# A change to a kernel

A Trainium2 kernel in raw Bass. Each change is traced through the code before it is run; then its result is given, and at the end why.

## The inputs

From the reference program:

~~~python
D_MODEL = 1024
BATCH = 1
SEQ = 1024
DEPTH = 1
CHUNK = 64
Q_BLOCK = 128
N_MIXERS = 3
SB_HEADS = 16
SB_HEAD_DIM = D_MODEL // SB_HEADS
CONV_WIDTH = 3
ML_HEADS = 8
ML_QK_DIM = D_MODEL // (2 * ML_HEADS)
ML_V_DIM = D_MODEL // ML_HEADS
ML_QK_WIDTH = ML_HEADS * ML_QK_DIM
ML_IN_WIDTH = 2 * ML_QK_WIDTH + 2 * D_MODEL + 2 * ML_HEADS
D_FF = ((8 * D_MODEL + 3 * 256 - 1) // (3 * 256)) * 256
N_SB = (DEPTH + 2) // N_MIXERS
N_GC = (DEPTH + 1) // N_MIXERS
N_ML = DEPTH // N_MIXERS
RMS_EPS = 1e-6
kernel_name = "hybrid_stickbreak_conv_mlstm_encoder"
_drawn_inputs = setup_inputs
def setup_inputs(seed: int = 0) -> dict:
    key = jax.random.key(seed)
    ks = jax.random.split(key, 20)
    f32 = jnp.float32
    def dense(k, shape):
        return jax.random.normal(k, shape, f32) * (shape[-2] ** -0.5)
    def gain(k):
        return 1.0 + 0.05 * jax.random.normal(k, (DEPTH, D_MODEL), f32)
    return {
        "x": jax.random.normal(ks[0], (BATCH, SEQ, D_MODEL), f32),
        "ln_mix_pre": gain(ks[1]),
        "ln_mix_post": gain(ks[2]),
        "ln_ffn_pre": gain(ks[3]),
        "ln_ffn_post": gain(ks[4]),
        "sb_w_qkv": dense(ks[5], (N_SB, D_MODEL, 3 * D_MODEL)),
        "sb_w_o": dense(ks[6], (N_SB, D_MODEL, D_MODEL)),
        "gc_w_in": dense(ks[7], (N_GC, D_MODEL, 3 * D_MODEL)),
        "gc_conv_w": jax.random.normal(ks[8], (N_GC, CONV_WIDTH, D_MODEL), f32) * (CONV_WIDTH ** -0.5),
        "gc_conv_b": 0.02 * jax.random.normal(ks[9], (N_GC, D_MODEL), f32),
        "gc_w_out": dense(ks[10], (N_GC, D_MODEL, D_MODEL)),
        "ml_w_in": dense(ks[11], (N_ML, D_MODEL, ML_IN_WIDTH)),
        "ml_b_i": 0.1 * jax.random.normal(ks[12], (N_ML, ML_HEADS), f32),
        "ml_b_f": 3.0 + 0.5 * jax.random.normal(ks[13], (N_ML, ML_HEADS), f32),
        "ml_w_out": dense(ks[14], (N_ML, D_MODEL, D_MODEL)),
        "ffn_w_gu": dense(ks[15], (DEPTH, D_MODEL, 2 * D_FF)),
        "ffn_w_down": dense(ks[16], (DEPTH, D_FF, D_MODEL)),
    }
def setup_inputs(seed=0):
    import zlib
    import numpy as np
    out = dict(_drawn_inputs(seed))
    spreads = {}
    factors = {}
    for name, (base, spread) in spreads.items():
        noise = np.random.default_rng([zlib.crc32(name.encode()), seed]).standard_normal(out[name].shape)
        drawn = base * np.exp(spread * noise) if base else spread * noise
        out[name] = __import__('jax').numpy.asarray(drawn.astype(out[name].dtype))
    for name, factor in factors.items():
        out[name] = (out[name] * factor).astype(out[name].dtype)
    return out
~~~

## The kernel

This version passes the check below. Parts that the changes do not touch are left out, as marked.

~~~python
from contextlib import ExitStack
import concourse.bass as bass
from concourse import mybir
F32 = mybir.dt.float32
F32R = mybir.dt.float32r
ALU = mybir.AluOpType
ACT = mybir.ActivationFunctionType
P = 128
D = 1024
SEQ = 1024
KT = D // P
NT = SEQ // P
HALF = 512
HD = 64
PAIRS = D // (2 * HD)
D_FF = ((8 * D + 3 * 256 - 1) // (3 * 256)) * 256
NF = D_FF // P
NG = NF // 2
Z_SCALE = HD ** -0.5
EPS = 1e-6
UNITS1 = 4 * PAIRS
RING = 4
UNITS = UNITS1 + 3 * NF
SLOTS = 20
GROUP = 5
ROWS = {"X": (0, 1, 6, 7), "Y": (2, 3, 4, 5)}
GROUPS = [(0, "X"), (1, "X"), (0, "Y"), (1, "Y")]
GROUP_W = 18 * P
Z_COLS = [(0, 512), (512, 1024), (1024, 1536), (1536, 1920), (1920, 2304)]
def width(r):
    return SEQ - P * r
ROW_OFF = {x: [sum(width(r) for r in rows[:k]) for k in range(4)] for x, rows in ROWS.items()}
ROW_END = {x: [ROW_OFF[x][k] + width(r) for k, r in enumerate(rows)] for x, rows in ROWS.items()}
Q_POS = {r: 4 * c + k for c, x in enumerate("XY") for k, r in enumerate(ROWS[x])}
def z_parts(x, c):
    c0, c1 = Z_COLS[c]
    parts = []
    for k, r in enumerate(ROWS[x]):
        a, e = max(c0, ROW_OFF[x][k]), min(c1, ROW_END[x][k])
        if a < e:
            parts.append((r, P * r + a - ROW_OFF[x][k], P * r + e - ROW_OFF[x][k], a, e))
    return parts
def last_chunk(x, k):
    return next(c for c, (_, c1) in enumerate(Z_COLS) if c1 >= ROW_END[x][k])
def stay_end(x, c):
    return Z_COLS[c][1] - (1 if Z_COLS[c][1] in ROW_END[x] else 0)
def rows_under(x, end):
    return sum(off < end for off in ROW_OFF[x])
T_CHUNKS = {"X": [(0, (0, 1)), (0, (2, 3)), (0, (4, 5)), (0, (6, 7)), (2, (6, 7))],
            "Y": [(0, (2, 3)), (0, (4, 5)), (0, (6, 7)), (2, (4, 5)), (2, (6, 7))]}
def t_blocks(x, c):
    k, js = T_CHUNKS[x][c]
    out, at = [], 0
    for j in js:
        ks = [m for m in (k, k + 1) if ROWS[x][m] <= j]
        out.append((j, ks, at))
        at += P * len(ks)
    return out, at
ROW_WORK = {"X": {2: [("scan", 0)], 3: [("mul", 0)], 4: [("scan", 1)], 5: [("mul", 1), ("scan", 2)],
                  6: [("scan", 3), ("mul", 2), ("mul", 3)]},
            "Y": {2: [("scan", 0)], 3: [("scan", 1), ("mul", 0)], 4: [("scan", 2), ("mul", 1)],
                  5: [("scan", 3), ("mul", 2)], 6: [("mul", 3)]}}
def row_work(s, first, tail):
    n, c = divmod(s, GROUP)
    if c < 2:
        if n == 0 and first or tail and n > 0:
            return []
        return [(n - 1, kind, k) for kind, k in ROW_WORK[GROUPS[n - 1][1]].get(c + GROUP, [])]
    return [] if tail else [(n, kind, k) for kind, k in ROW_WORK[GROUPS[n][1]].get(c, [])]
T_LAG = 7
AV_LAG = 2
T_PER_STEP = SLOTS + 2
T_START = 2 * NT
V_SLOT = {6: 0, 9: 1}
def t_slot(s):
    at = (s - T_LAG) % SLOTS
    n = s + sum(v < s for v in V_SLOT)
    if s not in V_SLOT:
        return [(n, "a", at)]
    if V_SLOT[s] == 0:
        return [(n, "a", at), (n + 1, "v", 0)]
    return [(n, "v", 1), (n + 1, "a", at)]
def t_index(p, n):
    return T_START - T_LAG + T_PER_STEP * p + n
def a_number(t_slot_of_step, s):
    return t_slot_of_step + s - T_LAG
ACC_OFF = {"v": 0, "k": 2, "q": 4}
UNIT_OFF = {"v": 0, "k": 1, "q": 2}
SPLIT_SLOT = {1: "v", 8: "k", 14: "q"}
VT_SLOT = {5: 0, 8: 1}
K_SLOT, Q_SLOT = {10: 0, 14: 1}, 17
WO_SPLIT = {s: j for j, s in enumerate((8, 9, 10, 12, 13, 15, 16, 18))}
PARTS_UPTO = [12 * (s // 5) + (0, 2, 4, 7, 9)[s % 5] for s in range(SLOTS + 1)]
def acc_base(p):
    return 4 if isinstance(p, int) and p == 0 else 10 + 6 * (p - 1)
def unit_base(p):
    return 2 if isinstance(p, int) and p == 0 else 5 + 3 * (p - 1)
def step_units(p, kind):
    return acc_base(p) + ACC_OFF[kind], unit_base(p) + UNIT_OFF[kind]
def unit_parity(par, first, kind):
    return UNIT_OFF[kind] % 2 if first else (UNIT_OFF[kind] + par) % 2
def fill_parts(s):
    parts = [("vkq"[n // 16], n % 16 // 8, n % 8) for n in range(PARTS_UPTO[s], PARTS_UPTO[s + 1])]
    return parts[:1], parts[1:]
ACC_END = acc_base(PAIRS - 1) + 2
WO_UNIT = unit_base(PAIRS - 1) + 1
T_TRANS = T_START + T_PER_STEP * PAIRS
T_END = T_TRANS + 2 * NT
O_SLOT = {19: 0, 9: 1}
TAIL_SLOTS = 10
WO_TAIL = {s: [(n // 16, n % 16 // 8, n % 8) for n in range(4 * (s - 1), 4 * s)] for s in range(1, 9)}
Z_ALL = SLOTS * PAIRS
FIRST_ACC = [("k", 0), ("q", 1), ("k", 1), ("q", 0)]
FIRST_PARTS = {3: [(0, range(0, 2))], 4: [(0, range(2, KT))], 6: [(1, range(0, 5))],
               7: [(1, range(5, KT))],
               NT: [(2, range(KT)), (3, range(KT))]}
FIRST_TILES = [4, 6, 8, 8]
def square_index(kind, t, c=0):
    return NT + 3 * t + (2 if kind == "x2" else c)
def unit_row(n):
    if n >= WO_UNIT:
        j = n - WO_UNIT
        return n if n >= UNITS1 or j == PAIRS - 1 else 6 + 4 * j
    if n < 5:
        return n
    p, kind = divmod(n - 5, 3)
    return 5 + 4 * p + (0, 2, 3)[kind]
def ring(m):
    return (0, 2, 1)[m % 3]
def encoder_layer(nc, x, g_mix_pre, g_mix_post, g_ffn_pre, g_ffn_post, units, out):
    ctx = ExitStack()
    with ctx:
        def sem(name):
            return ctx.enter_context(nc.semaphore(name))
        def alloc(stack, name, shape, dt=F32):
            return stack.enter_context(nc.sbuf_tensor(name, shape, dt))
        hnT_hi = alloc(ctx, "hnT_hi", [P, KT, SEQ], F32R)
        hnT_lo = alloc(ctx, "hnT_lo", [P, KT, SEQ], F32R)
        acc = alloc(ctx, "acc", [P, NT, D])
# ... lines 140 to 148 left out
        mhalf = alloc(ctx, "mhalf", [P, 1])
        with ExitStack() as one:
            A = alloc(one, "A", [P, 2, GROUP_W])
            with ExitStack() as qk:
                q_hi2 = alloc(qk, "q_hi2", [P, 2, SEQ], F32R)
                q_lo2 = alloc(qk, "q_lo2", [P, 2, SEQ], F32R)
                k_a = alloc(qk, "k_a", [P, 2, SEQ], F32R)
                k_b = alloc(qk, "k_b", [P, 2, SEQ], F32R)
                vT = alloc(qk, "vT", [P, HALF])
                V = alloc(qk, "V", [P, NT, 2, 3, HD], F32R)
                stay = alloc(qk, "stay", [P, GROUP_W + 4])
                AT_hi = alloc(qk, "AT_hi", [P, 2, HALF], F32R)
                AT_lo = alloc(qk, "AT_lo", [P, 2, HALF], F32R)
            with ExitStack() as tr:
                o_hi_t = alloc(tr, "o_hi_t", [P, 2, PAIRS, P], F32R)
                o_lo_t = alloc(tr, "o_lo_t", [P, 2, PAIRS, P], F32R)
                g_post_t = alloc(tr, "g_post_t", [P, D])
                x_in = alloc(tr, "x_in", [P, 2, D])
                hn_t = alloc(tr, "hn_t", [P, RING, D])
# ... lines 168 to 182 left out
        bank = [ctx.enter_context(nc.psum_tensor(f"bank{n}", [P, HALF], F32)) for n in range(8)]
        ACCB = bank[0:2]
        ZB = bank[2:4]
        TB = bank[4:6]
        OB = bank[6:8]
        FIRST_ACC_B = ACCB + OB
        GATEB, UPB = ZB, OB
        YB = ACCB + TB
        MIXB = ACCB + ZB
        FIRST_GATE_B = [ZB[0], ACCB[0], ZB[1], ACCB[1]]
        def x2(t, c=None):
            ks = slice(0, PAIRS) if c is None else slice(4 * c, 4 * c + 4)
            return acc[:, ks, t * P:(t + 1) * P]
        def blocks(ap):
            return ap.rearrange("p (k c) -> p k c", c=P)
        def token_half(ap, kind, c):
            if kind == "q":
                return ap.rearrange("p (g n) -> p g n", n=2 * P)[:, 0:4:3, :] if c == 0 else ap[:, 2 * P:6 * P]
            return ap[:, c * HALF:(c + 1) * HALF]
        OWN = [slice(0, HD), slice(HD, P)]
        OTHER = [OWN[1], OWN[0]]
        def k_tile(h, par):
            return k_b[:, par, :] if h else k_a[:, par, :]
        w_hi = [w_hi01[:, 0, :], w_hi01[:, 1, :], w_hi2[:, :], hnT_hi[:, 0, :]]
        w_lo = [w_lo01[:, 0, :], w_lo01[:, 1, :], w_lo2[:, :], hnT_lo[:, 0, :]]
        LAST_SLOT = 3
        x_tile = [sem(f"x_tile{t}") for t in range(NT)]
        raw_in = [sem("raw_in0"), sem("raw_in1")]
        gain_in = sem("gain_in")
        gain2_in = sem("gain2_in")
        gain3_in = sem("gain3_in")
# ... lines 214 to 216 left out
        zeros = sem("zeros")
# ... lines 218 to 229 left out
        t_lo = sem("t_lo")
        acc_full = sem("acc_full")
        acc_hi = sem("acc_hi")
        acc_free = sem("acc_free")
        z_full = sem("z_full")
        sig_done = sem("sig_done")
        scan_done = sem("scan_done")
        row_done = sem("row_done")
        av_done = sem("av_done")
        o_done = sem("o_done")
        o_hi = sem("o_hi")
        o_lo = sem("o_lo")
        gate_full = sem("gate_full")
        up_full = sem("up_full")
        sg_ready = sem("sg_ready")
        silu_ready = sem("silu_ready")
        prod_ready = sem("prod_ready")
        h_hi_ready = sem("h_hi_ready")
        h_ready = sem("h_ready")
# ... lines 249 to 259 left out
        def _(sp):
            for t in range(4):
                sp.dma_start(acc[:, t, :], x_tiles[:, t, :]).then_inc(x_tile[t], 16)
            sp.dma_start(raw[:, 0, :], units[0]).then_inc(raw_in[0], 16)
            for t in range(4, NT):
                sp.dma_start(acc[:, t, :], x_tiles[:, t, :]).then_inc(x_tile[t], 16)
            sp.dma_start(raw[:, 1, :], units[1]).then_inc(raw_in[1], 16)
            for n in range(2, UNITS1):
# ... lines 268 to 283 left out
        def _(act):
            def split_hi(n, slot, raw_slot, count):
                act.wait_ge(raw_in[raw_slot], count)
                nc.scalar.activation(w_hi[slot], raw[:, raw_slot, :], ACT.Copy).then_inc(w_hi_ready, 1)
            def raw_count(n, parity):
                return 16 * (n // 2 + 1) if isinstance(n, int) else 8 * (n - parity) + 16
            def t_hi_copy(index, out_ap, in_ap):
                act.wait_ge(t_full, index + 1)
                nc.scalar.activation(out_ap, in_ap, ACT.Copy).then_inc(t_hi, 1)
            act.dma_start(g_pre_s[:, :], g_mix_pre.partition_broadcast(P)).then_inc(gain_in, 16)
            def start_hi(t):
                for half in range(2):
                    n = 2 * t + half
                    t_hi_copy(n, hnT_hi[:, 4 * half:4 * half + 4, t * P:(t + 1) * P],
                              TB[n % 2][:, :].rearrange("p (k c) -> p k c", k=4))
# ... lines 299 to 311 left out
            start_hi(NT - 1)
            def qk_hi(index, kind, par, c, src):
                act.wait_ge(acc_full, index + 1)
                cols = slice(c * HALF, (c + 1) * HALF)
                for h in range(2):
                    dst = q_hi2[:, h, :] if kind == "q" else k_tile(h, par)
                    copy = nc.scalar.activation(dst[OWN[h], cols], src[OWN[h], :], ACT.Copy)
                    if kind == "q":
                        copy = nc.scalar.activation(dst[OTHER[h], cols], src[OWN[h], :], ACT.Copy)
                copy.then_inc(acc_hi, 1)
# ... lines 322 to 325 left out
            def split_next(p, par, first, kind):
                index, n = step_units(p, kind)
                slot = 1 - unit_parity(par, first, kind)
                act.wait_ge(acc_full, index)
                split_hi(n + 1, slot, slot, raw_count(n + 1, slot))
            def split_wo(j):
                n = WO_UNIT + j
                act.wait_ge(acc_full, ACC_END)
                act.wait_ge(raw_in[n % 2], 16 * (n // 2 + 1))
                nc.scalar.activation(hnT_hi[:, j, :], raw[:, n % 2, :], ACT.Copy).then_inc(w_hi_ready, 1)
            def o_copy(p, half_q):
                act.wait_ge(av_done, SLOTS * p + (SLOTS if half_q else SLOTS // 2))
                o_p = acc[:, p, :] if isinstance(p, int) else acc[:, bass.ds(p, 1), :].rearrange("q a n -> q (a n)")
                if half_q:
                    nc.scalar.activation(o_p[:, 2 * P:6 * P], OB[1][:, :], ACT.Copy).then_inc(o_done, 1)
                else:
                    nc.scalar.activation(o_p.rearrange("q (g n) -> q g n", n=2 * P)[:, 0:4:3, :],
                                         OB[0][:, :].rearrange("q (g n) -> q g n", n=2 * P),
                                         ACT.Copy).then_inc(o_done, 1)
            def o_hi_copy(t):
                act.wait_ge(o_done, 2 * PAIRS - (1 if t in ROWS["X"] else 0))
                if t >= 2:
                    act.wait_ge(mix_full, 2 * t - 2)
                nc.scalar.activation(o_hi_t[:, t % 2, :, :], acc[:, :, t * P:(t + 1) * P], ACT.Copy).then_inc(o_hi, 1)
            def step(p, par, first=False, proj=True, slots=SLOTS):
                tail = slots < SLOTS
                for s in range(slots):
                    if s in VT_SLOT and not tail:
                        c = VT_SLOT[s]
                        act.wait_ge(acc_full, acc_base(p) + c + 1)
                        act.wait_ge(acc_free, acc_base(p) + c)
                        nc.scalar.activation(vT[:, :], ACCB[c][:, :],
                                             ACT.Copy).then_inc(acc_free, 1)
                    for n, kind, at in t_slot(s):
                        g = t_index(p, n)
                        if kind == "v" and not tail:
                            if not first:
                                act.wait_ge(av_done, SLOTS * p - (4 if at == 0 else 0))
                            t_hi_copy(g, V[:, 4 * at:4 * at + 4, 0, 0:3:2, :],
                                      TB[(n - T_LAG) % 2][:, :].rearrange("p (k h c) -> p k h c", k=4, h=2))
                        elif kind == "a" and not (first and s < T_LAG) and not (tail and s >= T_LAG):
                            a = a_number(SLOTS * p, s)
                            if not (isinstance(a, int) and a < 2):
                                act.wait_ge(av_done, a - 1)
                            _, w = t_blocks(GROUPS[at // GROUP][1], at % GROUP)
                            t_hi_copy(g, AT_hi[:, (s - T_LAG) % 2, 0:w], TB[(n - T_LAG) % 2][:, 0:w])
                    if not tail:
                        n, c = divmod(s, GROUP)
                        x, before = GROUPS[n][1], GROUPS[n - 1][1]
                        z = SLOTS * p + s
                        c0, c1 = Z_COLS[c]
                        e1 = stay_end(x, c)
                        if not (first and n == 0):
                            act.wait_ge(row_done, 16 * p + 4 * (n - 1) + rows_under(before, e1 + 1))
                        act.wait_ge(z_full, z + 1)
                        nc.scalar.activation(A[:, n % 2, c0:c1], ZB[s % 2][:, 0:c1 - c0],
                                             ACT.Sigmoid, scale=Z_SCALE)
                        nc.scalar.activation(stay[:, 1 + c0:1 + e1], ZB[s % 2][:, 0:e1 - c0],
                                             ACT.Sigmoid, scale=-Z_SCALE).then_inc(sig_done, 1)
                    if s == 0 and not first and not tail:
                        qk_hi(acc_base(p) - 1, "q", par, 1, ACCB[1])
                    if proj and s in K_SLOT and not tail:
                        qk_hi(step_units(p, "k")[0] + K_SLOT[s], "k", 1 - par, K_SLOT[s], ACCB[K_SLOT[s]])
                    if proj and s == Q_SLOT and not tail:
                        qk_hi(step_units(p, "q")[0], "q", 1 - par, 0, ACCB[0])
                    if O_SLOT.get(s) == 0 and not tail:
                        o_copy(p, 0)
                    if O_SLOT.get(s) == 1 and not first:
                        o_copy(p - 1, 1)
                    if proj and s in SPLIT_SLOT:
                        split_next(p, par, first, SPLIT_SLOT[s])
                    if not proj and not tail and s in WO_SPLIT:
                        split_wo(WO_SPLIT[s])
                    if tail and s in (0, 3):
                        o_hi_copy(s // 3)
            step(0, 0, first=True)
            with act.Fori(0, PAIRS // 2 - 1) as i:
                for u in range(2):
                    step(2 * i + 1 + u, (1 + u) % 2)
            step(PAIRS - 1, 1, proj=False)
            def split_at(m, waits):
                for s, v in waits:
                    act.wait_ge(s, v)
                split_hi(UNITS1 + m, ring(m), m % 2, 16 * ((UNITS1 + m) // 2 + 1))
# ... lines 410 to 414 left out
            step(PAIRS, 0, proj=False, slots=TAIL_SLOTS)
            act.wait_ge(av_done, Z_ALL)
            act.dma_start(g_ffn_t[:, :], g_ffn_pre.partition_broadcast(P)).then_inc(gain2_in, 16)
            for t in range(NT):
# ... lines 419 to 439 left out
            def ffn_chunk(g, e, par, c):
                n = 4 * g + 2 * e + c
                act.wait_ge(up_full, n + 1)
                if not (isinstance(n, int) and n < 2):
                    act.wait_ge(h_ready, n - 1)
                gate_b = FIRST_GATE_B[2 * e + c] if isinstance(g, int) and g == 0 else GATEB[c]
                nc.scalar.activation(sg[:, c, :], gate_b[:, :], ACT.Sigmoid).then_inc(sg_ready, 1)
                act.wait_ge(prod_ready, n + 1)
                nc.scalar.activation(h_hi[:, par, e, c * HALF:(c + 1) * HALF], sg[:, c, :],
                                     ACT.Copy).then_inc(h_hi_ready, 1)
            ffn_chunk(0, 0, 0, 0)
            split_at(3, [(gate_full, 3)])
# ... lines 452 to 457 left out
                def split(off, s, count):
                    act.wait_ge(s, count)
                    n = UNITS1 + base + off
                    rp = off % 2
                    rc = 16 * (n // 2 + 1) if isinstance(n, int) else 8 * (n - rp) + 16
                    split_hi(n, ring(m_mod + off), rp, rc)
# ... lines 464 to 486 left out
        def _(pool):
# ... lines 488 to 496 left out
            def split_lo(n, slot, raw_slot):
                pool.wait_ge(w_hi_ready, n + 1)
                nc.gpsimd.tensor_tensor(w_lo[slot], raw[:, raw_slot, :], w_hi[slot].bitcast(F32),
                                        ALU.subtract).then_inc(w_ready, 1)
            def inverse_rms(col, count):
                nc.gpsimd.tensor_scalar(ms[:, col:col + 1], ss[:, col:col + 1], 1.0 / D, EPS,
                                        ALU.mult, ALU.add).then_inc(ms_done, 1)
                pool.wait_ge(ms_done, count + 1)
                nc.gpsimd.tensor_tensor(rstd[:, col:col + 1], ms[:, col:col + 1], mhalf[:, :],
                                        ALU.pow).then_inc(rstd_done, 1)
# ... lines 507 to 512 left out
            split_lo(2, 0, 0)
            def step(p, par, first=False, proj=True):
                for s in range(SLOTS):
                    if proj and s in SPLIT_SLOT:
                        kind = SPLIT_SLOT[s]
                        slot = 1 - unit_parity(par, first, kind)
                        split_lo(step_units(p, kind)[1] + 1, slot, slot)
                    if not proj and s in WO_SPLIT:
                        j = WO_SPLIT[s]
                        n = WO_UNIT + j
                        pool.wait_ge(w_hi_ready, n + 1)
                        nc.gpsimd.tensor_tensor(hnT_lo[:, j, :], raw[:, n % 2, :], hnT_hi[:, j, :].bitcast(F32),
                                                ALU.subtract).then_inc(w_ready, 1)
# ... lines 526 to 531 left out
            for t in range(NT):
                pool.wait_ge(sq_done, square_index("mix", t, 1) + 1)
                nc.gpsimd.tensor_tensor(ss[:, NT + t:NT + t + 1], ss_mix[:, 2 * t:2 * t + 1],
                                        ss_mix[:, 2 * t + 1:2 * t + 2], ALU.add).then_inc(mix_sum, 1)
                pool.wait_ge(mix_sum, t + 1)
                inverse_rms(NT + t, NT + 2 * t)
                pool.wait_ge(mix_scaled, 2 * t + 2)
                pool.wait_ge(x_again[t % 2], 16 * (t // 2 + 1))
                nc.gpsimd.tensor_tensor(x2(t), x2(t), blocks(x_in[:, t % 2, :]), ALU.add).then_inc(x2_ready, 1)
                pool.wait_ge(sq_done, square_index("x2", t) + 1)
                inverse_rms(2 * NT + t, NT + 2 * t + 1)
                if t in (1, 2):
                    split_lo(UNITS1 + t, ring(t), t % 2)
            def h_lo_chunk(g, e, par, c):
                n = 4 * g + 2 * e + c
                pool.wait_ge(h_hi_ready, n + 1)
                cols = slice(c * HALF, (c + 1) * HALF)
                nc.gpsimd.tensor_tensor(h_lo[:, par, e, cols], sg[:, c, :], h_hi[:, par, e, cols].bitcast(F32),
                                        ALU.subtract).then_inc(h_ready, 1)
# ... lines 551 to 571 left out
            for t in range(NT):
                pool.wait_ge(ysq_done, 2 * t + 2)
                nc.gpsimd.tensor_tensor(ss[:, 3 * NT + t:3 * NT + t + 1], ss[:, 2 * t:2 * t + 1],
                                        ss[:, 2 * t + 1:2 * t + 2], ALU.add).then_inc(ms_done, 1)
                pool.wait_ge(ms_done, 3 * NT + 2 * t + 1)
                nc.gpsimd.tensor_scalar(ms[:, t:t + 1], ss[:, 3 * NT + t:3 * NT + t + 1], 1.0 / D, EPS,
                                        ALU.mult, ALU.add).then_inc(ms_done, 1)
                pool.wait_ge(ms_done, 3 * NT + 2 * t + 2)
                nc.gpsimd.tensor_tensor(rstd[:, t:t + 1], ms[:, t:t + 1], mhalf[:, :],
                                        ALU.pow).then_inc(rstd_done, 1)
                if t % 2:
                    pool.wait_ge(y_scaled, t)
                    nc.gpsimd.tensor_tensor(blocks(y[:, t - 1, :]), blocks(y[:, t - 1, :]), x2(t - 1),
                                            ALU.add).then_inc(even_out, 1)
        @block.vector
        def _(dve):
            def t_lo_sub(index, out_ap, in_ap, hi_ap):
                dve.wait_ge(t_hi, index + 1)
                nc.vector.tensor_tensor(out_ap, in_ap, hi_ap.bitcast(F32), ALU.subtract).then_inc(t_lo, 1)
            def norm_lo(index, t, half):
                ks, cols = slice(4 * half, 4 * half + 4), slice(t * P, (t + 1) * P)
                t_lo_sub(index, hnT_lo[:, ks, cols], TB[index % 2][:, :].rearrange("p (k c) -> p k c", k=4),
                         hnT_hi[:, ks, cols])
            nc.vector.memset(V[:, :, :, 1, :].bitcast(F32), 0.0).then_inc(zeros, 1)
            nc.vector.memset(stay[:, :], 0.0).then_inc(zeros, 1)
            for h in range(2):
                nc.vector.memset(q_lo2[OTHER[h], h, :].bitcast(F32), 0.0).then_inc(zeros, 1)
            dve.wait_ge(consts, 5)
            dve.wait_ge(gain_in, 16)
            for t in range(NT + 1):
                if t < NT:
                    dve.wait_ge(rstd_done, t + 1)
                    if t >= 2:
                        dve.wait_ge(t_full, 2 * (t - 1))
                    nc.vector.scalar_tensor_tensor(out=hn_s[:, t % 2, :], in0=acc[:, t, :],
                                                   scalar=rstd[:, t:t + 1], in1=g_pre_s[:, :],
# ... lines 608 to 611 left out
            def qk_lo(hi_count, kind, par, c, src):
                dve.wait_ge(acc_hi, hi_count)
                cols = slice(c * HALF, (c + 1) * HALF)
                for h in range(2):
                    hi = q_hi2[OWN[h], h, cols] if kind == "q" else k_tile(h, par)[OWN[h], cols]
                    lo = q_lo2[OWN[h], h, cols] if kind == "q" else k_tile(h, par)[OTHER[h], cols]
                    sub = nc.vector.tensor_tensor(lo, src[OWN[h], :], hi.bitcast(F32), ALU.subtract)
                sub.then_inc(acc_free, 1)
            for n, (kind, c) in enumerate(FIRST_ACC):
                qk_lo(n + 1, kind, 0, c, FIRST_ACC_B[n])
            def projections(p, par, s, first, proj):
                if s == 0 and not first:
                    qk_lo(4 * p + 4, "q", par, 1, ACCB[1])
                if proj and s in K_SLOT:
                    qk_lo(4 * p + 4 + K_SLOT[s] + 1, "k", 1 - par, K_SLOT[s], ACCB[K_SLOT[s]])
                if proj and s == Q_SLOT:
                    qk_lo(4 * p + 4 + 3, "q", 1 - par, 0, ACCB[0])
            def o_lo_sub(t):
                dve.wait_ge(o_hi, t + 1)
                nc.vector.tensor_tensor(o_lo_t[:, t % 2, :, :], acc[:, :, t * P:(t + 1) * P],
                                        o_hi_t[:, t % 2, :, :].bitcast(F32), ALU.subtract).then_inc(o_lo, 1)
            def step(p, par, first=False, proj=True, slots=SLOTS):
                tail = slots < SLOTS
                for s in range(slots):
                    for n, kind, at in t_slot(s):
                        g = t_index(p, n)
                        if kind == "v" and not tail:
                            t_lo_sub(g, V[:, 4 * at:4 * at + 4, 1, 0:3:2, :],
                                     TB[(n - T_LAG) % 2][:, :].rearrange("p (k h c) -> p k h c", k=4, h=2),
                                     V[:, 4 * at:4 * at + 4, 0, 0:3:2, :])
                        elif kind == "a" and not (first and s < T_LAG) and not (tail and s >= T_LAG):
                            _, w = t_blocks(GROUPS[at // GROUP][1], at % GROUP)
                            t_lo_sub(g, AT_lo[:, (s - T_LAG) % 2, 0:w], TB[(n - T_LAG) % 2][:, 0:w], AT_hi[:, (s - T_LAG) % 2, 0:w])
                    for n, kind, k in row_work(s, first, tail):
                        h, x = GROUPS[n]
                        row = 16 * p + 4 * n + k
                        w, off = width(ROWS[x][k]), ROW_OFF[x][k]
                        st, a = stay[:, off:off + w], A[:, h, off:off + w]
                        if kind == "scan":
                            dve.wait_ge(sig_done, SLOTS * p + GROUP * n + last_chunk(x, k) + 1)
                            nc.vector.tensor_tensor_scan(st, st, diag_one[:, 0:w], 0.0, ALU.mult,
                                                         ALU.add).then_inc(scan_done, 1)
                        else:
                            dve.wait_ge(scan_done, row + 1)
                            nc.vector.tensor_tensor(a, a, st, ALU.mult).then_inc(row_done, 1)
                    if not tail:
                        projections(p, par, s, first, proj)
                    if tail and s in (0, 3):
                        o_lo_sub(s // 3)
            step(0, 0, first=True)
            with dve.Fori(0, PAIRS // 2 - 1) as i:
                for u in range(2):
                    step(2 * i + 1 + u, (1 + u) % 2)
            step(PAIRS - 1, 1, proj=False)
            step(PAIRS, 0, proj=False, slots=TAIL_SLOTS)
            def hn(t):
                dve.wait_ge(rstd_done, NT + 2 * t + 2)
                if t >= RING:
                    dve.wait_ge(t_full, T_TRANS + 2 * (t - RING) + 2)
                nc.vector.scalar_tensor_tensor(out=blocks(hn_t[:, t % RING, :]), in0=x2(t),
                                               scalar=rstd[:, 2 * NT + t:2 * NT + t + 1],
                                               in1=blocks(g_ffn_t[:, :]), op0=ALU.mult,
                                               op1=ALU.mult).then_inc(hn_ready, 1)
            dve.wait_ge(gain2_in, 32)
            for t in range(NT):
                dve.wait_ge(rstd_done, NT + 2 * t + 1)
                for c in range(2):
                    nc.vector.scalar_tensor_tensor(out=x2(t, c), in0=blocks(MIXB[(2 * t + c) % 4][:, :]),
# ... lines 680 to 686 left out
            def norm_tile(t):
                for half in range(2):
                    norm_lo(T_TRANS + 2 * t + half, t, half)
# ... lines 690 to 696 left out
            def ffn_chunk(g, e, par, c):
                n = 4 * g + 2 * e + c
                dve.wait_ge(sg_ready, n + 1)
                gate_b = FIRST_GATE_B[2 * e + c] if isinstance(g, int) and g == 0 else GATEB[c]
                nc.vector.tensor_tensor(sg[:, c, :], gate_b[:, :], sg[:, c, :], ALU.mult).then_inc(silu_ready, 1)
                dve.wait_ge(silu_ready, n + 1)
                nc.vector.tensor_tensor(sg[:, c, :], UPB[c][:, :], sg[:, c, :], ALU.mult).then_inc(prod_ready, 1)
            for e in range(2):
                for c in range(2):
                    ffn_chunk(0, e, 0, c)
            dve.wait_ge(y_zero, 1)
            def y_add(g, k):
                n = 16 * g + k
                dve.wait_ge(y_full, n + 1)
                cols = slice((k % 2) * HALF, (k % 2 + 1) * HALF)
                nc.vector.tensor_tensor(y[:, k // 2, cols], YB[k % 4][:, :], y[:, k // 2, cols],
                                        ALU.add).then_inc(y_free, 1)
            with dve.Fori(0, (NG - 1) // 2) as i:
                for u in range(2):
# ... lines 716 to 718 left out
                    for c in range(2):
                        ffn_chunk(g, 1, par, c)
                    dve.wait_ge(prod_ready, 4 * g + 4)
                    for k in range(16):
                        y_add(g - 1, k)
            dve.wait_ge(y_free, 16 * (NG - 1))
            dve.wait_ge(gain3_in, 16)
            def scale_out(t, cols):
                dve.wait_ge(rstd_done, 3 * NT + t + 1)
                nc.vector.scalar_tensor_tensor(out=y[:, t, cols], in0=y[:, t, cols], scalar=rstd[:, t:t + 1],
                                               in1=g_out[:, cols], op0=ALU.mult, op1=ALU.mult).then_inc(y_scaled, 1)
            def add_out(t, cols, count):
                dve.wait_ge(y_scaled, count)
                nc.vector.tensor_tensor(blocks(y[:, t, cols]), blocks(y[:, t, cols]),
                                        acc[:, cols.start // P:cols.stop // P, t * P:(t + 1) * P],
                                        ALU.add).then_inc(odd_out, 1)
            for t in range(NT):
                y_add(NG - 1, 2 * t)
# ... lines 737 to 746 left out
        def _(pe):
            def project_tiles(kind, c, slot, kts, dst):
                out_ap = dst[:, :].rearrange("p (g n) -> p g n", n=2 * P) if kind == "q" and c == 0 else dst[:, :]
                for kt in kts:
                    wh = w_hi[slot][:, kt * P:(kt + 1) * P]
                    wl = w_lo[slot][:, kt * P:(kt + 1) * P]
                    hi, lo = (token_half(t[:, kt, :], kind, c) for t in (hnT_hi, hnT_lo))
                    nc.tensor.matmul(out_ap, wh, hi, start=(kt == 0), stop=False)
                    nc.tensor.matmul(out_ap, wh, lo, start=False, stop=False)
                    mm = nc.tensor.matmul(out_ap, wl, hi, start=False, stop=(kt == KT - 1))
                if kts[-1] == KT - 1:
                    mm.then_inc(acc_full, 1)
            def transpose_norm(n, src, half):
                if n >= 2:
                    pe.wait_ge(t_lo, n - 1)
                for q in range(4):
                    k = 4 * half + q
                    mm = nc.tensor.transpose(TB[n % 2][:, q * P:(q + 1) * P], src[:, k * P:(k + 1) * P], ident[:, :])
                mm.then_inc(t_full, 1)
            pe.wait_ge(consts, 5)
            pe.wait_ge(zeros, 4)
            for t in range(NT + 1):
                if t < NT:
                    pe.wait_ge(hn_ready, t + 1)
                    for half in range(2):
                        transpose_norm(2 * t + half, hn_s[:, t % 2, :], half)
                for n, kts in FIRST_PARTS.get(t, []):
                    kind, c = FIRST_ACC[n]
                    unit = "kq".index(kind)
                    pe.wait_ge(w_ready, unit + 1)
                    pe.wait_ge(t_lo, 2 * FIRST_TILES[n])
                    project_tiles(kind, c, unit, kts, FIRST_ACC_B[n])
            def fill(p, par, first, parts, proj):
                for kind, c, kt in parts:
                    if proj or kind == "v":
                        index, n = step_units(p, kind)
                        if c == 0 and kt == 0:
                            pe.wait_ge(w_ready, n + 1)
                        if kt == 0:
                            pe.wait_ge(acc_free, index + c - 1)
                        project_tiles(kind, c, unit_parity(par, first, kind), range(kt, kt + 1), ACCB[c])
            def wo_part(t, c, j):
# ... lines 789 to 798 left out
                if j == PAIRS - 1:
                    mm.then_inc(mix_full, 1)
            def step(p, par, first=False, proj=True, slots=SLOTS):
                tail = slots < SLOTS
                for s in range(slots):
                    dp, at = (0, s - AV_LAG) if s >= AV_LAG else (-1, s - AV_LAG + SLOTS)
                    if not (first and s < T_LAG + AV_LAG) and not (tail and s >= T_LAG + AV_LAG):
                        z = (at - T_LAG) % SLOTS
                        h, x = GROUPS[z // GROUP]
                        half_q = "XY".index(x)
                        g = next(n for n, kind, _ in t_slot(at) if kind == "a")
                        if z % (SLOTS // 2) == 0 and not (first or isinstance(p, int) and p == 0):
                            pe.wait_ge(o_done, 2 * (p - 1) + half_q + 1)
                        pe.wait_ge(t_lo, t_index(p + dp, g) + 1)
                        blocks_, _ = t_blocks(x, z % GROUP)
                        for m, (j, ks, c0) in enumerate(blocks_):
                            w = P * len(ks)
                            dst = OB[half_q][:, P * ks[0]:P * ks[0] + w]
                            vh = V[:, j, 0, h:h + 2, :].rearrange("p a c -> p (a c)")
                            vl = V[:, j, 1, h:h + 2, :].rearrange("p a c -> p (a c)")
                            hi, lo = AT_hi[:, (s - T_LAG) % 2, c0:c0 + w], AT_lo[:, (s - T_LAG) % 2, c0:c0 + w]
                            nc.tensor.matmul(dst, vl, hi, start=(z % (SLOTS // 2) == 0 and m == 0), stop=False,
                                             skip_group_check=True)
                            nc.tensor.matmul(dst, vh, hi, start=False, stop=False, skip_group_check=True)
                            mm = nc.tensor.matmul(dst, vh, lo, start=False,
                                                  stop=(z % (SLOTS // 2) == SLOTS // 2 - 1 and m == 1),
                                                  skip_group_check=True)
                        mm.then_inc(av_done, 1)
                    if not tail:
                        fill(p, par, first, fill_parts(s)[0], proj)
                    for n, kind, at in t_slot(s):
                        g = t_index(p, n)
                        if kind == "v" and not tail:
                            pe.wait_ge(t_lo, g - 1)
                            pe.wait_ge(acc_free, acc_base(p) + 1 + at)
                            for q in range(4):
                                mm = nc.tensor.transpose(TB[(n - T_LAG) % 2][:, q * P:(q + 1) * P],
                                                         vT[:, q * P:(q + 1) * P], ident[:, :])
                            mm.then_inc(t_full, 1)
                        elif kind == "a" and not (first and s < T_LAG) and not (tail and s >= T_LAG):
                            pe.wait_ge(t_lo, g - 1)
                            group, c = divmod(at, GROUP)
                            h, x = GROUPS[group]
                            group -= 4 if s < T_LAG else 0
                            pe.wait_ge(row_done, 16 * p + 4 * group + T_CHUNKS[x][c][0] + 2)
                            for j, ks, c0 in t_blocks(x, c)[0]:
                                for q, k in enumerate(ks):
                                    src = ROW_OFF[x][k] + P * (j - ROWS[x][k])
                                    mm = nc.tensor.transpose(TB[(n - T_LAG) % 2][:, c0 + q * P:c0 + (q + 1) * P],
                                                             A[:, h, src:src + P], ident[:, :])
                            mm.then_inc(t_full, 1)
                    if not tail:
                        n, c = divmod(s, GROUP)
# ... lines 852 to 861 left out
                        for m, (r, a, e, c0, c1) in enumerate(parts):
# ... lines 863 to 865 left out
                            mm = nc.tensor.matmul(dst, q_lo2[:, h, qs], kk[:, a:e], start=False, stop=True)
                        mm.then_inc(z_full, 1)
                        fill(p, par, first, fill_parts(s)[1], proj)
                    elif s in WO_TAIL:
# ... lines 870 to 885 left out
            def gate_up(is_up, c, slot, bank_ap):
                cols = slice(c * HALF, (c + 1) * HALF)
                for kt in range(KT):
                    wh = w_hi[slot][:, kt * P:(kt + 1) * P]
                    wl = w_lo[slot][:, kt * P:(kt + 1) * P]
                    nc.tensor.matmul(bank_ap, wh, hnT_hi[:, kt, cols], start=(kt == 0), stop=False)
                    nc.tensor.matmul(bank_ap, wh, hnT_lo[:, kt, cols], start=False, stop=False)
                    mm = nc.tensor.matmul(bank_ap, wl, hnT_hi[:, kt, cols], start=False, stop=(kt == KT - 1))
                mm.then_inc(up_full if is_up else gate_full, 1)
            def gate_up_first(m, c):
                pe.wait_ge(w_ready, UNITS1 + m + 1)
                if m % 2 == 0:
                    dst = FIRST_GATE_B[m + c]
                else:
                    dst = UPB[c]
                    if m == 3:
                        pe.wait_ge(prod_ready, c + 1)
                gate_up(m % 2 == 1, c, ring(m), dst[:, :])
            def norm_transpose(t):
                pe.wait_ge(hn_ready, NT + t + 1)
                for half in range(2):
                    transpose_norm(T_TRANS + 2 * t + half, hn_t[:, t % RING, :], half)
# ... lines 908 to 911 left out
            for t, m in ((RING, 0), (RING + 2, 2)):
                gate_up_first(m, 0)
                norm_transpose(t)
                norm_transpose(t + 1)
            def down(g, par, slots, last=False):
                pe.wait_ge(h_ready, 4 * g + 4)
                for k in range(16):
# ... lines 919 to 948 left out
def kernel(**inputs):
# ... lines 950 to 954 left out
    def col_units(w, n):
        return w[:, n * P:(n + 1) * P].reshape(KT, P, P).transpose(1, 0, 2).reshape(P, D)
# ... lines 957 to 980 left out
    args = [nc.dram_tensor(n, t.shape, _mybir.dt.from_np(t.dtype), kind="ExternalInput").ap()
            for n, t in arrays.items()]
    args.append(nc.dram_tensor("out_0", a["x"].shape, _mybir.dt.float32, kind="ExternalOutput").ap())
# ... lines 984 to 987 left out
~~~

## The check

Each version is built for the chip and then run in the instruction-level simulator with its race detector on. The run must end, and the outputs must be finite and agree with the reference within bounds. A version can fail by a data race, a semaphore race, a deadlock, NaN or inf, wrong values, a read of memory that it has not written, or a refusal by the build. The simulator fills memory that was never written with NaN and refuses most reads of bytes that still belong to an earlier tile.

## Change 1, to the kernel above

~~~diff
--- before.py
+++ after.py
@@ -106,8 +106,10 @@
 WO_UNIT = unit_base(PAIRS - 1) + 1
 T_TRANS = T_START + T_PER_STEP * PAIRS
 T_END = T_TRANS + 2 * NT
-O_SLOT = {19: 0, 9: 1}
+O_COPY = {14: (0, 0), 19: (0, 1), 4: (-1, 2), 9: (-1, 3)}
+O_ADD = {15: (0, 0), 0: (-1, 1), 5: (-1, 2), 10: (-1, 3)}
 TAIL_SLOTS = 10
+TAIL_O = {0: 0, 3: 1}
 WO_TAIL = {s: [(n // 16, n % 16 // 8, n % 8) for n in range(4 * (s - 1), 4 * s)] for s in range(1, 9)}
 Z_ALL = SLOTS * PAIRS
 FIRST_ACC = [("k", 0), ("q", 1), ("k", 1), ("q", 0)]
@@ -155,7 +157,7 @@
                 k_a = alloc(qk, "k_a", [P, 2, SEQ], F32R)
                 k_b = alloc(qk, "k_b", [P, 2, SEQ], F32R)
                 vT = alloc(qk, "vT", [P, HALF])
-                V = alloc(qk, "V", [P, NT, 2, 3, HD], F32R)
+                V = alloc(qk, "V", [P, NT, 4, HD], F32R)
                 stay = alloc(qk, "stay", [P, GROUP_W + 4])
                 AT_hi = alloc(qk, "AT_hi", [P, 2, HALF], F32R)
                 AT_lo = alloc(qk, "AT_lo", [P, 2, HALF], F32R)
@@ -201,6 +203,14 @@
             return ap[:, c * HALF:(c + 1) * HALF]
         OWN = [slice(0, HD), slice(HD, P)]
         OTHER = [OWN[1], OWN[0]]
+        def values(o_p, group):
+            h, x = GROUPS[group]
+            return (o_p.rearrange("q (g n) -> q g n", n=2 * P)[OWN[h], 0:4:3, :] if x == "X"
+                    else o_p[OWN[h], 2 * P:6 * P])
+        def values_bank(group, part):
+            h, x = GROUPS[group]
+            b = OB[h][part, :]
+            return b.rearrange("q (g n) -> q g n", n=2 * P) if x == "X" else b
         def k_tile(h, par):
             return k_b[:, par, :] if h else k_a[:, par, :]
         w_hi = [w_hi01[:, 0, :], w_hi01[:, 1, :], w_hi2[:, :], hnT_hi[:, 0, :]]
@@ -236,6 +246,7 @@
         scan_done = sem("scan_done")
         row_done = sem("row_done")
         av_done = sem("av_done")
+        o_moved = sem("o_moved")
         o_done = sem("o_done")
         o_hi = sem("o_hi")
         o_lo = sem("o_lo")
@@ -333,17 +344,13 @@
                 act.wait_ge(acc_full, ACC_END)
                 act.wait_ge(raw_in[n % 2], 16 * (n // 2 + 1))
                 nc.scalar.activation(hnT_hi[:, j, :], raw[:, n % 2, :], ACT.Copy).then_inc(w_hi_ready, 1)
-            def o_copy(p, half_q):
-                act.wait_ge(av_done, SLOTS * p + (SLOTS if half_q else SLOTS // 2))
+            def o_move(p, group):
+                act.wait_ge(av_done, SLOTS * p + GROUP * (group + 1))
                 o_p = acc[:, p, :] if isinstance(p, int) else acc[:, bass.ds(p, 1), :].rearrange("q a n -> q (a n)")
-                if half_q:
-                    nc.scalar.activation(o_p[:, 2 * P:6 * P], OB[1][:, :], ACT.Copy).then_inc(o_done, 1)
-                else:
-                    nc.scalar.activation(o_p.rearrange("q (g n) -> q g n", n=2 * P)[:, 0:4:3, :],
-                                         OB[0][:, :].rearrange("q (g n) -> q g n", n=2 * P),
-                                         ACT.Copy).then_inc(o_done, 1)
+                nc.scalar.activation(values(o_p, group), values_bank(group, OTHER[GROUPS[group][0]]),
+                                     ACT.Copy).then_inc(o_moved, 1)
             def o_hi_copy(t):
-                act.wait_ge(o_done, 2 * PAIRS - (1 if t in ROWS["X"] else 0))
+                act.wait_ge(o_done, 4 * PAIRS - (2 if t in ROWS["X"] else 0))
                 if t >= 2:
                     act.wait_ge(mix_full, 2 * t - 2)
                 nc.scalar.activation(o_hi_t[:, t % 2, :, :], acc[:, :, t * P:(t + 1) * P], ACT.Copy).then_inc(o_hi, 1)
@@ -361,7 +368,7 @@
                         if kind == "v" and not tail:
                             if not first:
                                 act.wait_ge(av_done, SLOTS * p - (4 if at == 0 else 0))
-                            t_hi_copy(g, V[:, 4 * at:4 * at + 4, 0, 0:3:2, :],
+                            t_hi_copy(g, V[:, 4 * at:4 * at + 4, 0:4:3, :],
                                       TB[(n - T_LAG) % 2][:, :].rearrange("p (k h c) -> p k h c", k=4, h=2))
                         elif kind == "a" and not (first and s < T_LAG) and not (tail and s >= T_LAG):
                             a = a_number(SLOTS * p, s)
@@ -388,16 +395,15 @@
                         qk_hi(step_units(p, "k")[0] + K_SLOT[s], "k", 1 - par, K_SLOT[s], ACCB[K_SLOT[s]])
                     if proj and s == Q_SLOT and not tail:
                         qk_hi(step_units(p, "q")[0], "q", 1 - par, 0, ACCB[0])
-                    if O_SLOT.get(s) == 0 and not tail:
-                        o_copy(p, 0)
-                    if O_SLOT.get(s) == 1 and not first:
-                        o_copy(p - 1, 1)
+                    if s in O_COPY and not (first and O_COPY[s][0] < 0):
+                        dp, group = O_COPY[s]
+                        o_move(p + dp, group)
                     if proj and s in SPLIT_SLOT:
                         split_next(p, par, first, SPLIT_SLOT[s])
                     if not proj and not tail and s in WO_SPLIT:
                         split_wo(WO_SPLIT[s])
-                    if tail and s in (0, 3):
-                        o_hi_copy(s // 3)
+                    if tail and s in TAIL_O:
+                        o_hi_copy(TAIL_O[s])
             step(0, 0, first=True)
             with act.Fori(0, PAIRS // 2 - 1) as i:
                 for u in range(2):
@@ -592,7 +598,6 @@
                 ks, cols = slice(4 * half, 4 * half + 4), slice(t * P, (t + 1) * P)
                 t_lo_sub(index, hnT_lo[:, ks, cols], TB[index % 2][:, :].rearrange("p (k c) -> p k c", k=4),
                          hnT_hi[:, ks, cols])
-            nc.vector.memset(V[:, :, :, 1, :].bitcast(F32), 0.0).then_inc(zeros, 1)
             nc.vector.memset(stay[:, :], 0.0).then_inc(zeros, 1)
             for h in range(2):
                 nc.vector.memset(q_lo2[OTHER[h], h, :].bitcast(F32), 0.0).then_inc(zeros, 1)
@@ -626,6 +631,11 @@
                     qk_lo(4 * p + 4 + K_SLOT[s] + 1, "k", 1 - par, K_SLOT[s], ACCB[K_SLOT[s]])
                 if proj and s == Q_SLOT:
                     qk_lo(4 * p + 4 + 3, "q", 1 - par, 0, ACCB[0])
+            def o_add(p, group):
+                dve.wait_ge(o_moved, 4 * p + group + 1)
+                o_p = acc[:, p, :] if isinstance(p, int) else acc[:, bass.ds(p, 1), :].rearrange("q a n -> q (a n)")
+                o = values(o_p, group)
+                nc.vector.tensor_tensor(o, values_bank(group, OWN[GROUPS[group][0]]), o, ALU.add).then_inc(o_done, 1)
             def o_lo_sub(t):
                 dve.wait_ge(o_hi, t + 1)
                 nc.vector.tensor_tensor(o_lo_t[:, t % 2, :, :], acc[:, :, t * P:(t + 1) * P],
@@ -636,9 +646,9 @@
                     for n, kind, at in t_slot(s):
                         g = t_index(p, n)
                         if kind == "v" and not tail:
-                            t_lo_sub(g, V[:, 4 * at:4 * at + 4, 1, 0:3:2, :],
+                            t_lo_sub(g, V[:, 4 * at:4 * at + 4, 1:3, :],
                                      TB[(n - T_LAG) % 2][:, :].rearrange("p (k h c) -> p k h c", k=4, h=2),
-                                     V[:, 4 * at:4 * at + 4, 0, 0:3:2, :])
+                                     V[:, 4 * at:4 * at + 4, 0:4:3, :])
                         elif kind == "a" and not (first and s < T_LAG) and not (tail and s >= T_LAG):
                             _, w = t_blocks(GROUPS[at // GROUP][1], at % GROUP)
                             t_lo_sub(g, AT_lo[:, (s - T_LAG) % 2, 0:w], TB[(n - T_LAG) % 2][:, 0:w], AT_hi[:, (s - T_LAG) % 2, 0:w])
@@ -656,8 +666,11 @@
                             nc.vector.tensor_tensor(a, a, st, ALU.mult).then_inc(row_done, 1)
                     if not tail:
                         projections(p, par, s, first, proj)
-                    if tail and s in (0, 3):
-                        o_lo_sub(s // 3)
+                    if s in O_ADD and not (first and O_ADD[s][0] < 0):
+                        dp, group = O_ADD[s]
+                        o_add(p + dp, group)
+                    if tail and s in TAIL_O:
+                        o_lo_sub(TAIL_O[s])
             step(0, 0, first=True)
             with dve.Fori(0, PAIRS // 2 - 1) as i:
                 for u in range(2):
@@ -764,7 +777,7 @@
                     mm = nc.tensor.transpose(TB[n % 2][:, q * P:(q + 1) * P], src[:, k * P:(k + 1) * P], ident[:, :])
                 mm.then_inc(t_full, 1)
             pe.wait_ge(consts, 5)
-            pe.wait_ge(zeros, 4)
+            pe.wait_ge(zeros, 3)
             for t in range(NT + 1):
                 if t < NT:
                     pe.wait_ge(hn_ready, t + 1)
@@ -805,23 +818,20 @@
                     if not (first and s < T_LAG + AV_LAG) and not (tail and s >= T_LAG + AV_LAG):
                         z = (at - T_LAG) % SLOTS
                         h, x = GROUPS[z // GROUP]
-                        half_q = "XY".index(x)
                         g = next(n for n, kind, _ in t_slot(at) if kind == "a")
-                        if z % (SLOTS // 2) == 0 and not (first or isinstance(p, int) and p == 0):
-                            pe.wait_ge(o_done, 2 * (p - 1) + half_q + 1)
+                        group = 4 * (p + dp) + z // GROUP
+                        if z % GROUP == 0 and not (isinstance(group, int) and group < 2):
+                            pe.wait_ge(o_done, group - 1)
                         pe.wait_ge(t_lo, t_index(p + dp, g) + 1)
                         blocks_, _ = t_blocks(x, z % GROUP)
                         for m, (j, ks, c0) in enumerate(blocks_):
                             w = P * len(ks)
-                            dst = OB[half_q][:, P * ks[0]:P * ks[0] + w]
-                            vh = V[:, j, 0, h:h + 2, :].rearrange("p a c -> p (a c)")
-                            vl = V[:, j, 1, h:h + 2, :].rearrange("p a c -> p (a c)")
+                            dst = OB[h][:, P * ks[0]:P * ks[0] + w]
+                            v = V[:, j, 2 * h:2 * h + 2, :].rearrange("p a c -> p (a c)")
                             hi, lo = AT_hi[:, (s - T_LAG) % 2, c0:c0 + w], AT_lo[:, (s - T_LAG) % 2, c0:c0 + w]
-                            nc.tensor.matmul(dst, vl, hi, start=(z % (SLOTS // 2) == 0 and m == 0), stop=False,
+                            nc.tensor.matmul(dst, v, hi, start=(z % GROUP == 0 and m == 0), stop=False,
                                              skip_group_check=True)
-                            nc.tensor.matmul(dst, vh, hi, start=False, stop=False, skip_group_check=True)
-                            mm = nc.tensor.matmul(dst, vh, lo, start=False,
-                                                  stop=(z % (SLOTS // 2) == SLOTS // 2 - 1 and m == 1),
+                            mm = nc.tensor.matmul(dst, v, lo, start=False, stop=(z % GROUP == GROUP - 1 and m == 1),
                                                   skip_group_check=True)
                         mm.then_inc(av_done, 1)
                     if not tail:
~~~

### Trace

1. The diff, hunk by hunk.
   - Constants: `O_SLOT` is replaced by `O_COPY` and `O_ADD` (step to (pair offset, group)). `TAIL_O` is new.
   - `V` goes from [P, NT, 2, 3, HD] to [P, NT, 4, HD].
   - New helpers `values` and `values_bank` slice `acc[:, p, :]` and `OB[h]` by partition half.
   - New semaphore `o_moved`.
   - ScalarE: `o_copy` becomes `o_move`; the `o_hi_copy` count goes from 2 to 4 per pair; the V high write uses slots 0 and 3.
   - VectorE: the V memset goes; `o_add` is new and increments `o_done`; the V low write uses slots 1 and 2.
   - TensorE: `zeros` wait 4 to 3; the AV product goes to `OB[h]` with two matmuls instead of three, a start per group, and a new `o_done` wait.

2. V layout. Head 0 takes slots 0:2 (high, low); head 1 takes 2:4 (low, high). `v = V[:, j, 2 * h:2 * h + 2, :]` therefore puts the high product on partitions `OWN[h]` and the low product on `OTHER[h]`. `0:4:3` gives 0 and 3, `1:3` gives 1 and 2, so each head matches the (k h c) view of TB. All four slots are written, so the removed memset leaves no unwritten part. Per partition, V shrinks from 8·6·64·4 = 12288 bytes to 8192, so space closes too.

3. `zeros`. The remaining increments are one for `stay` and two for `q_lo2`, three in all. `pe.wait_ge(zeros, 3)` is exact.

4. Operand legality. `o_move` is a ScalarE copy from one partition half of PSUM to the other half of SBUF; `qk_hi` already prints such a shift for its `OTHER` copy. `o_add` takes one PSUM input and one SBUF input, both starting in `OWN[h]`. The Trainium skill's PSUM page allows a VectorE instruction at most one PSUM tensor input, and the count here is one. Both are fp32. The output of `o_add` exactly overlaps its SBUF input, with no shift.

5. Accumulation. Could starting once per group lose sums? Group X, c=0, m=0 writes columns 0:128 with start. By the PSUM page this clears the bits of the whole bank on the written quadrants (128 output partitions, all four). Later columns meet a clear bit, overwrite, then add. Each group has its bank to itself: groups 0 and 2 in `OB[0]`, 1 and 3 in `OB[1]`. This needs the bank drained two groups back, which is what `o_done >= group - 1` expresses, if `group` is numbered correctly.

6. Which pair does an AV chunk belong to? The transposes say: `at = (s - T_LAG) % SLOTS` and `group -= 4 if s < T_LAG else 0`, so transposes at steps 0..6 are of pair p-1. AV runs two steps later, so AV at steps 0..8 belongs to pair p-1 and at 9..19 to pair p. The new code writes `group = 4 * (p + dp) + z // GROUP`, where `dp` is -1 only for `s < AV_LAG`, that is s = 0, 1. `dp` locates the step whose transpose is awaited (`t_index(p + dp, g)`), which is another quantity. Does any group start fall in s = 2..8?

7. Starts by hand, with z = (at - 7) % 20:
   - s=9: at=7, z=0, group 4p, wait 4p-1. Right pair.
   - s=14: at=12, z=5, group 4p+1, wait 4p. Right pair.
   - s=19: at=17, z=10, group 4p+2, wait 4p+1. Right pair.
   - s=4: at=2, z=15, dp=0, group computed 4p+3, wait 4p+2. The chunk is really group 4(p-1)+3, whose bank needs only 4(p-1)+2.
   
   So one start in four waits for a count four too high. The removed code tested `z % (SLOTS // 2) == 0`, which met only s=9 and s=19, where p is the right pair; its formula never met this case.

8. Can 4p+2 be reached there? Take pair 0 first. Steps s<9 are skipped by `first`. s=9 gives group 0 and s=14 group 1, both skipped by `group < 2`. s=19 gives group 2 and waits for `o_done >= 1`. AV increments at s=9..13 make `av_done` 5; `o_move(0, 0)` at ScalarE s=14 waits for 5; `o_add(0, 0)` at VectorE s=15 gives `o_done` 1. TensorE passes s=19, and `av_done` becomes 11.

9. Step p=1, the first trip of the Fori (i=0, u=0). `O_COPY[19]` = (0, 1) on ScalarE at the end of step 0 needs `av_done` 10, which holds. VectorE s=0 runs `o_add(0, 1)`, so `o_done` reaches 2. TensorE s=0..3 runs z=11..14 and `av_done` reaches 15. At s=4 it must wait for `o_done >= 4*1 + 3 - 1 = 6`; in the Fori `group` is not an int, so the guard does not skip it.

10. Who could raise `o_done` to 6? `o_move(0, 2)` at s=4 needs `av_done` 15 and can pass, so `o_add(0, 2)` at s=5 can bring `o_done` to 3 if the rest of its queue allows. `o_move(0, 3)` needs `av_done` 20, but only TensorE at s=4..8 makes 16..20, and it stands in front of the wait. Only `o_add` increments `o_done` in the printed code. The count stops at 3 at most, below 6, and TensorE never passes. The other engines then starve: ScalarE's `z_full` waits and VectorE's `t_hi` and `sig_done` waits depend on it.

11. Could something fail sooner? `OB` also holds two of the first projections; TensorE's `fill` of v with c=1 waits for `acc_free >= 4` before AV begins at s=9, so these are read out. V's reuse in step 1 starts only with `av_done >= 16`, beyond 15, so it is not reached. `o_move` reads one half of `OB[h]` before `o_add` reads the other, ordered by `o_moved`; group 2 in `OB[0]` starts only after `o_done` 1. No earlier race shows. The tail's counts (`4 * PAIRS`, less 2 for X) match the increments but are not reached. Of `step`, the left-out lines are in the score part after `fill_parts(s)[0]`, and the verdict does not rest on them.

12. Weighing. Layout, operands, banks and tail counts close. The wait at s=4 names the current pair's group 3 instead of the previous pair's, and asks for adds whose products TensorE itself must make later. That is a cycle on every schedule, met in the second pair. The forecast is a deadlock.

Verdict before the run: it deadlocks (chance of passing: 3 in 100).

### Result

The version deadlocked.

~~~text
DeadlockException: Deadlock detected!
simulate(): machine quiescent with 7 timeline(s) still parked — deadlock:
  Core 0: ACT waits for PE, PE waits for DVE, DVE waits for ACT.
  The program has branches, so an instruction said to be still to come may never run.
  Core 0: ACT is stuck at I-489 (RegisterAlu, just before kernel.py:303): av_done (Sem138) is 15 and must be >= 16. PE I-3979 (Matmult, kernel.py:834) adds 1 on each pass of its loop, and PE is stuck in that loop at I-4104; 68 more instructions would add to it.
  Core 0: PE is stuck at I-4104 (RegisterAlu, just before kernel.py:832): o_done (Sem140) is 2 and must be >= 6. DVE I-2356 (TensorTensor, kernel.py:638) adds 1 on each pass of its loop, and DVE is stuck in that loop at I-2390; 13 more instructions would add to it.
  Core 0: DVE is stuck at I-2390 (TensorTensor, kernel.py:596): t_hi (Sem129) is 35 and must be >= 36. ACT I-411 (Activation, kernel.py:303) adds 1 on each pass of its loop, and ACT is stuck in that loop at I-489; 88 more instructions would add to it.
  Core 0: PL is stuck at I-1824 (TensorTensor, kernel.py:505): w_hi_ready (Sem118) is 7 and must be >= 8. ACT I-456 (Activation, kernel.py:298) adds 1 on each pass of its loop, and ACT is stuck in that loop at I-489; 31 more instructions would add to it.
  Core 0: SP is stuck at I-77 (DMACopy, kernel.py:280): w_ready (Sem119) is 7 and must be >= 8. PL I-1820 (TensorTensor, kernel.py:505) adds 1 on each pass of its loop, and PL is stuck in that loop at I-1824; 31 more instructions would add to it.
~~~

## Trying a fix

Steps 7, 9 and 10 found it: PE's wait at s=4 (`o_done` 2, needs 6) should ask for 2, using pair p-1 through s=8. Beyond them, `TAIL_SLOTS = 10` never reaches `O_ADD[10]`, so the last pair's group 3 also needs its add after the tail.

~~~diff
--- before.py
+++ after.py
@@ -678,4 +678,5 @@
             step(PAIRS - 1, 1, proj=False)
             step(PAIRS, 0, proj=False, slots=TAIL_SLOTS)
+            o_add(PAIRS - 1, 3)
             def hn(t):
                 dve.wait_ge(rstd_done, NT + 2 * t + 2)
@@ -820,5 +821,5 @@
                         h, x = GROUPS[z // GROUP]
                         g = next(n for n, kind, _ in t_slot(at) if kind == "a")
-                        group = 4 * (p + dp) + z // GROUP
+                        group = 4 * (p if s >= T_LAG + AV_LAG else p - 1) + z // GROUP
                         if z % GROUP == 0 and not (isinstance(group, int) and group < 2):
                             pe.wait_ge(o_done, group - 1)
~~~

At s=4 TensorE now needs the add of the previous pair's group 1, made at VectorE s=0; the other three starts keep their counts. The added call takes `o_done` from 31 to 32, the count `o_hi_copy` needs for Y tiles, and its `o_move` runs at tail s=9. The smaller `V` moves `stay` under part of `hn_t`, whose writes follow the last scans. Left-out allocations and tail lines are the remaining risk. Chance of passing: 87 in 100.

The patched version passed the check.

The run confirms that the two hunks together pass the simulated check; the patched version was not run on a chip. Neither hunk was tested alone, so the need for the tail add rests on the printed counts. The patch cures the waits, asks only for the add that drains the bank, and gives up no part of the change. By the printed lines, raising `TAIL_SLOTS` to 11 would also reach `O_ADD[10]`.

## Why change 1 failed

The rule comes from the code: a bank needs only the group two places earlier drained, so a start waits for `group - 1` adds, with `group` numbered by the pair that its product belongs to. `dp` names the step whose transpose is awaited, and is -1 only at steps 0 and 1, while products of the pair before run through step 8. Before the change the only starts were at steps 9 and 19, where `p` is the right pair.

The printed counts show a second fault. Every increment that a later wait counts must be made by code that runs, in a step or after the steps. The old tail of ten steps reached the last `o_copy`, at step 9. The change ends each pair with an `o_add` at step 10, which steps 0 to 9 of the tail leave out. `o_done` would end at 31, where `o_hi_copy` waits for `4 * PAIRS` = 32 for a Y tile.

A chip would hang too: the Trainium skill's page on hangs names unsatisfiable semaphore waits as a cause.

The trace in hindsight. Step 7 decided it, and holds: the start at step 4 is numbered one pair too high.

Step 10: "`o_move(0, 2)` at s=4 needs `av_done` 15 and can pass" is false. ACT first waits for `av_done` 16 for the `AT_hi` copy of the same step, so `o_done` stays at 2.

Step 11: "The tail's counts (...) match the increments" is false. With `TAIL_SLOTS = 10`, step 10 of `O_ADD` never runs in the tail. This second hang was missed. No run showed it alone; the patched version adds the missing call after the tail. Step 12's statement that the tail counts close repeats the error.

Step 11 also places all the left-out lines of `step` in the score part, but the body under `elif s in WO_TAIL:` is left out too. The verdict rested on no left-out lines.

To carry over. When a wait is renumbered per group in a pipelined loop, evaluate its pair offset at every step where the new guard fires, not just where the old one did. Also check that the shortened tail runs each step at which the last increments are placed, or that code after it makes them.
